# A change to a kernel

A Trainium2 kernel in Tile. Each change is traced through the code before it is run; then its result is given, and at the end why.

## The inputs

From the reference program:

~~~python
D_MODEL = 1024
BATCH = 1
SEQ = 512
DEPTH = 1
D_MIX = D_MODEL
N_HEADS = 8
N_KV_HEADS = 2
HEAD_DIM = 64
D_ATTN = N_HEADS * HEAD_DIM
D_KV = N_KV_HEADS * HEAD_DIM
WINDOW = 128
BLOCK = 128
D_GMLP = D_MIX - D_ATTN
CHUNK = 128
N_GMLP_GROUPS = 8
GMLP_GROUP_DIM = D_GMLP // N_GMLP_GROUPS
D_IN = D_ATTN + 2 * D_KV + 2 * D_GMLP
N_EXPERTS = 16
CAPACITY_FACTOR = 2
D_FF_EXPERT = 2816
EPS = 1e-6
MASK_VALUE = -1e30
kernel_name = "hymba_ec_hybrid_encoder_block"
_drawn_inputs = setup_inputs
def setup_inputs(seed: int = 0) -> dict:
    key = jax.random.key(seed)
    ks = jax.random.split(key, 24)
    nrm = jax.random.normal
    L, D = DEPTH, D_MODEL
    return {
        "x": nrm(ks[0], (BATCH, SEQ, D), jnp.float32),
        "c": nrm(ks[1], (BATCH, D), jnp.float32),
        "w_ada": nrm(ks[2], (L, D, 6 * D), jnp.float32) * (0.5 * D ** -0.5),
        "b_ada": 0.01 * nrm(ks[3], (L, 6 * D), jnp.float32),
        "norm_pre_mix": 1.0 + 0.1 * nrm(ks[4], (L, D), jnp.float32),
        "norm_post_mix": 1.0 + 0.1 * nrm(ks[5], (L, D), jnp.float32),
        "w_in": nrm(ks[6], (L, D, D_IN), jnp.float32) * D ** -0.5,
        "sink": 0.5 * nrm(ks[7], (L, N_HEADS), jnp.float32),
        "sgu_ln_g": 1.0 + 0.1 * nrm(ks[8], (L, D_GMLP), jnp.float32),
        "sgu_ln_b": 0.01 * nrm(ks[9], (L, D_GMLP), jnp.float32),
        "w_s": nrm(ks[10], (L, N_GMLP_GROUPS, CHUNK, CHUNK), jnp.float32) * CHUNK ** -0.5,
        "b_s": 1.0 + 0.1 * nrm(ks[11], (L, N_GMLP_GROUPS, CHUNK), jnp.float32),
        "norm_out_attn": 1.0 + 0.1 * nrm(ks[12], (L, D_ATTN), jnp.float32),
        "norm_out_gmlp": 1.0 + 0.1 * nrm(ks[13], (L, D_GMLP), jnp.float32),
        "w_out": nrm(ks[14], (L, D_MIX, D), jnp.float32) * D_MIX ** -0.5,
        "norm_pre_ffn": 1.0 + 0.1 * nrm(ks[15], (L, D), jnp.float32),
        "norm_post_ffn": 1.0 + 0.1 * nrm(ks[16], (L, D), jnp.float32),
        "w_router": nrm(ks[17], (L, D, N_EXPERTS), jnp.float32) * D ** -0.5,
        "w_gate": nrm(ks[18], (L, N_EXPERTS, D, D_FF_EXPERT), jnp.float32) * D ** -0.5,
        "w_up": nrm(ks[19], (L, N_EXPERTS, D, D_FF_EXPERT), jnp.float32) * D ** -0.5,
        "w_down": nrm(ks[20], (L, N_EXPERTS, D_FF_EXPERT, D), jnp.float32) * D_FF_EXPERT ** -0.5,
    }
def setup_inputs(seed=0):
    import zlib
    import numpy as np
    out = dict(_drawn_inputs(seed))
    spreads = {}
    factors = {'sink': 6.305, 'sgu_ln_b': 17.039}
    for name, (base, spread) in spreads.items():
        noise = np.random.default_rng([zlib.crc32(name.encode()), seed]).standard_normal(out[name].shape)
        drawn = base * np.exp(spread * noise) if base else spread * noise
        out[name] = __import__('jax').numpy.asarray(drawn.astype(out[name].dtype))
    for name, factor in factors.items():
        out[name] = (out[name] * factor).astype(out[name].dtype)
    return out
~~~

## The kernel

This version passes the check below. Parts that the changes do not touch are left out, as marked.

~~~python
from contextlib import ExitStack
import concourse.bass as bass
import concourse.tile as tile
from concourse import mybir
from concourse._compat import with_exitstack
F32 = mybir.dt.float32
F32R = mybir.dt.float32r
BF16 = mybir.dt.bfloat16
I32 = mybir.dt.int32
AF = mybir.ActivationFunctionType
OP = mybir.AluOpType
P = 128
S, D = 512, 1024
NB = S // P
KD = D // P
NH, NKV, HD = 8, 2, 64
DA = NH * HD
DKV = NKV * HD
DG = D - DA
NG = 8
DIN = DA + 2 * DKV + 2 * DG
NE = 16
FF = 2816
FH = FF // 2
CAP = 2 * S // NE
EPS = 1e-6
N1, N2 = 6, 3
RPAD = 248
_SET = dict(dynamic_dma_scratch_size=1024)
NJ = FH // P
LAG = 2
WPL = {0: 1, 1: 5, 2: 3, 3: 0}
ORDER = (0, 0, 0, 1, 2, 3)
SEQ = "d0 m1 q0 d1 m2 d2 m3 q1 d3 m4 q2 d4 m5 q3 d5 m6 q4 d6 m7 a0 q5 d7 a1 q6 a2 q7 a3"
U0 = 2
GS, RS = 20, 20
M3 = (10, 11, 12, 13, 15)
GV = 7
AE = (5, 11, 13)
YC = (10, 12, 14, 17)
HIP = (1, 3, 5, 7)
ZC = (7, 9, 11, 13)
XC = (13, 15, 17, 21)
OWS = (8, 9, 6, 7)
TINY = 2.0 ** -126
ALPHA = (2 / 3) ** 0.2
GUESS = 520466879.0
@with_exitstack
def encoder_block(ctx, tc, x, c, w_ada, b_ada, norm_pre_mix, norm_post_mix, w_in, sink, sgu_ln_g,
# ... lines 50 to 52 left out
    cp = ctx.enter_context(tc.tile_pool(name="cp", bufs=1))
    rs = ctx.enter_context(tc.tile_pool(name="rs", bufs=2))
    ps = ctx.enter_context(tc.tile_pool(name="ps", bufs=8, space=bass.MemoryType.PSUM))
    def phase(name, side, bufs=1):
        st = ExitStack()
        return st, st.enter_context(tc.tile_pool(name=name, bufs=bufs, side=side, reuse_waits="tile"))
# ... lines 59 to 61 left out
    def slot(shape, name="s"):
        return sl.tile([P] + shape, F32, name=name, tag="slot")
    def place(i, shape, dt, name):
        return cp.tile([P] + shape, dt, name=name, tag=f"place{i}")
    def bank(name="b"):
        return ps.tile([P, 512], F32, name=name, tag="bank")
    def rows_of(ap):
        return ap.rearrange("(k p) f -> p k f", p=P)
    def by_row(v):
        return v.rearrange("(k p) -> k p", p=P)
    prm = ea.tile([P, 2, P], F32, name="prm")
    prm2 = ea.tile([12, 2 * P], F32, name="prm2")
    col, prows = {}, {}
    def params(i, lst):
        row = 0
        for nm, ap, n in lst:
            nc.sync.dma_start(prm[row:row + n, i], ap)
            col[nm] = (i, row)
            row += n
        prows[i] = row
        return row
    np0 = params(0, (("c", by_row(c[0]), 8), ("ba", by_row(b_ada[0]), 48), ("npm", by_row(norm_pre_mix[0]), 8)))
    x_sb = cp.tile([P, NB, D], F32, name="x_sb")
# ... lines 85 to 96 left out
    def load_gu(s, i):
        lo = 1280 if s == "g" else 768
        t = slot([4, 512], name="wi") if i else place("gu".index(s), [4, 512], F32, "wi")
        nc.sync.dma_start(t, rows_of(w_in[0, i * 512:(i + 1) * 512, lo:lo + 512]))
        w_gu[s, i] = t
    def more_loads():
# ... lines 103 to 110 left out
        nsink = at.tile([P, NH], F32, name="nsink")
        nc.sync.dma_start(nsink, sink.to_broadcast([P, NH]))
        wr = cp.tile([P, KD, NE], F32, name="wr")
# ... lines 114 to 117 left out
        sgu = ea.tile([P, 2 * D], F32, name="sgu")
# ... lines 119 to 121 left out
    def load_wst():
        nonlocal wst
        wst = slot([NG, P], name="wst")
        nc.sync.dma_start(wst, w_s[0].rearrange("g t s -> t g s"))
    wsT = lng = lnb = wst = nsink = wr = None
    ident = cp.tile([P, P], F32, name="ident")
# ... lines 128 to 130 left out
    ones = cp.tile([P, 9], F32, name="ones")[:, 0:1]
    nc.gpsimd.memset(ones, 1.0)
    iota64 = cp.tile([P, CAP], F32, name="iota64")
    nc.gpsimd.iota(iota64, pattern=[[1, CAP]], base=0, channel_multiplier=0,
                   allow_small_or_imprecise_dtypes=True)
    before = cp.tile([P, 3 * P + S], BF16, name="before")
# ... lines 137 to 139 left out
    dist = at.tile([P, 3 * P], BF16, name="dist")
    qs = cp.tile([P, 4], F32, name="qs")
    for h in range(NH):
        nc.gpsimd.memset(qs[h // 4 * 64:h // 4 * 64 + 64, h % 4:h % 4 + 1], -HD ** -0.5 * 2.0 ** (h + 1))
    wsp = cp.tile([P, KD, 32], F32, name="wsp")
    nc.gpsimd.memset(wsp, 0.0)
    fold = cp.tile([P, NE], F32, name="fold")
    def t2k(shape, dt=F32, name="t2"):
        return ea.tile([P] + shape, dt, name=name, tag="t2", bufs=3)
    def make_dist():
        d, neg = t2k([3 * P]), t2k([3 * P])
        nc.gpsimd.iota(d, pattern=[[1, 3 * P]], base=-P, channel_multiplier=-1,
                       allow_small_or_imprecise_dtypes=True)
        nc.gpsimd.tensor_scalar(neg, d, -1.0, 0.0, op0=OP.mult, op1=OP.add)
        nc.vector.tensor_tensor(dist, d, neg, op=OP.max)
        nc.gpsimd.affine_select(out=dist, in_=dist, compare_op=OP.is_ge, fill=256e30, base=0,
                                pattern=[[1, 3 * P]], channel_multiplier=-1)
        nc.gpsimd.affine_select(out=dist, in_=dist, compare_op=OP.is_ge, fill=256e30, base=2 * P,
                                pattern=[[-1, 3 * P]], channel_multiplier=1)
    def rsqrt(dst, h, n):
        i = rs.tile([P, n], I32, name="rs_i", tag=f"rs_i{min(n, 2)}", bufs=2 if n == 1 else 1)
        nc.vector.tensor_scalar(i, h.bitcast(I32), -0.5, GUESS, op0=OP.mult, op1=OP.add)
        y = i.bitcast(F32)
        t = rs.tile([P, n], F32, name="rs_t", tag=f"rs_t{min(n, 2)}", bufs=2 if n == 1 else 1)
        def square():
            if n == 1:
                nc.vector.scalar_tensor_tensor(t, y, h, y, op0=OP.mult, op1=OP.mult)
            else:
                nc.vector.tensor_tensor(t, y, y, op=OP.mult)
                nc.vector.tensor_tensor(t, t, h, op=OP.mult)
        square()
        p = rs.tile([P, n], F32, name="rs_p", tag=f"rs_y{min(n, 2)}")
        nc.vector.scalar_tensor_tensor(p, t, 5 / 3 / ALPHA ** 2, t, op0=OP.add, op1=OP.mult)
        z = rs.tile([P, n], F32, name="rs_y", tag=f"rs_y{min(n, 2)}")
        nc.vector.scalar_tensor_tensor(z, p, 1.25 / ALPHA ** 4, y, op0=OP.add, op1=OP.mult)
        y = z
        square()
        nc.vector.scalar_tensor_tensor(dst, t, 1.5, y, op0=OP.add, op1=OP.mult)
    def sumsq(dst, src, junk):
        nc.scalar.activation(junk, src, AF.Square, accum_out=dst)
    pc = [cp.tile([P, n], F32, name=f"pc{i}") for i, n in enumerate((64, 64))]
    def pcol(nm, k, n=1):
        i, r = col[nm]
        return pc[i][:, r + k:r + k + n]
    def param_cols(i, n):
        p = bank("pp")
        nc.tensor.transpose(p[:, :n], prm[:n, i], ident[:n, :n])
        nc.vector.tensor_copy(pc[i][:, :n], p[:, :n])
    param_cols(0, np0)
    cs = cp.tile([P, 8], F32, name="cs")
    nc.scalar.activation(cs, pcol("c", 0, 8), AF.Exp, scale=-1.0)
    nc.vector.tensor_scalar(cs, cs, 1.0, None, op0=OP.add)
    nc.vector.reciprocal(cs, cs)
    nc.vector.tensor_tensor(cs, cs, pcol("c", 0, 8), op=OP.mult)
    nc.vector.tensor_scalar(pcol("ba", 8, 8), pcol("ba", 8, 8), 1.0, None, op0=OP.add)
    pp = cp.tile([P, 2, 12], F32, name="pp2")
    def pair_cols():
        p = bank("pp")
        for i in range(2):
            nc.tensor.transpose(p[:, i * 12:(i + 1) * 12], prm2[:, i::2], ident[:12, :12])
        nc.vector.tensor_copy(pp, p[:, :24].rearrange("p (i r) -> p i r", i=2))
        nc.vector.tensor_scalar(pp[:, :, 4:8], pp[:, :, 4:8], 1.0, None, op0=OP.add)
    junk = ea.tile([P, D], BF16, name="junk")
    ssx = cp.tile([P, NB], F32, name="ssx")
    rx = cp.tile([P, NB], F32, name="rx")
    xT = [place(i, [4, S], F32, "xT") for i in range(2)]
    rxb = ea.tile([P, S], F32, name="rxb")
    def x_cols(b):
        for i in range(2):
            p = bank()
            for k in range(4):
                kk = i * 4 + k
                nc.tensor.transpose(p[:, k * P:(k + 1) * P], x_sb[:, b, kk * P:(kk + 1) * P], ident)
            o, v = xT[i][:, :, b * P:(b + 1) * P], p.rearrange("p (k t) -> p k t", k=4)
            if b < NB - 1:
                nc.vector.tensor_copy(o, v)
            else:
                nc.scalar.activation(o, v, AF.Copy)
    def x_rsqrt(b0, b1):
        v = ssx[:, b0:b1]
        nc.vector.tensor_scalar(v, v, -0.5 / D, -0.5 * EPS, op0=OP.mult, op1=OP.add)
        rsqrt(rx[:, b0:b1], v, b1 - b0)
    def x_norm():
        p = bank("rxp")
        for b in range(NB):
            nc.tensor.transpose(p[:, b * P:(b + 1) * P], rx[:, b:b + 1].to_broadcast([P, P]), ident)
        nc.scalar.activation(rxb, p, AF.Copy)
    s1 = cp.tile([P, 8], F32, name="s1")
    sh1 = cp.tile([P, 8], F32, name="sh1")
    hhp = [place(i, [2, S], F32R, "hh") for i in "az"] + [place(3, [4, S], F32R, "hh")]
    hlp = [place(4 + i, [4, S], F32R, "hl") for i in range(2)]
    hh = [hhp[k // 2][:, k % 2] if k < 4 else hhp[2][:, k - 4] for k in range(KD)]
    hl = [hlp[k // 4][:, k % 4] for k in range(KD)]
    def mod_rows(pm, col, w, n, first, last):
        for j in range(4):
            o = pm[32 * j:32 * j + 32, :n]
            if len(w.shape) == 4:
                o = o.rearrange("p (q w) -> p q w", q=w.shape[2])
            nc.tensor.matmul(o, col.to_broadcast([P, 32]), w[:, j], start=first, stop=last, tile_position=(0, 32 * j))
    def mod_cols(rows, n):
        pt = bank("pt")
        for q in range(n // P):
            nc.tensor.transpose(pt[:, q * P:(q + 1) * P], rows[:, q * P:(q + 1) * P], ident)
        return pt[:, :n].rearrange("p (q j z) -> p q j z", j=4, z=32)[:, :, :, 0]
    def mod1_rows(k):
# ... lines 245 to 250 left out
        rows = rs.tile([P, P], F32, name="rows", bufs=1)
        nc.vector.tensor_copy(rows, pm[:, :P])
        m = mod_cols(rows, P)[:, 0]
        ms = rs.tile([P, 2], F32, name="ms")
        nc.vector.reduce_sum(ms, m.rearrange("p (s r) -> p s r", s=2), axis=mybir.AxisListType.X)
        mod1_end(k, ms[:, 0:1], ms[:, 1:2])
    def mod1_end(k, shift, scale):
        nc.vector.scalar_tensor_tensor(s1[:, k:k + 1], scale, pcol("ba", 8 + k), pcol("npm", k), op0=OP.add, op1=OP.mult)
        nc.vector.tensor_tensor(sh1[:, k:k + 1], shift, pcol("ba", k), op=OP.add)
    def modulate(k):
        hf = t2k([S])
        nc.vector.scalar_tensor_tensor(hf, xT[k // 4][:, k % 4], s1[:, k:k + 1], rxb, op0=OP.mult, op1=OP.mult)
        nc.scalar.activation(hh[k], hf, AF.Identity, bias=sh1[:, k:k + 1])
        nc.vector.scalar_tensor_tensor(hl[k], hf, sh1[:, k:k + 1], hh[k].bitcast(F32), op0=OP.add, op1=OP.subtract)
    def wparts():
        return (ea.tile([P, 640], F32R, name="wh", bufs=3), ea.tile([P, 640], F32R, name="wl", bufs=3))
    def split(hi, lo, src):
        nc.scalar.activation(hi, src, AF.Copy)
        nc.gpsimd.tensor_tensor(lo, src, hi.bitcast(F32), op=OP.subtract)
    def mm3(o, ah, al, bh, bl, start, stop):
        nc.tensor.matmul(o, ah, bh, start=start, stop=False)
        nc.tensor.matmul(o, ah, bl, start=False, stop=False)
        nc.tensor.matmul(o, al, bh, start=False, stop=stop)
    qkp = [bank("qkp") for _ in range(6)]
    def qkv(k):
        w = wq[k][1]
        wh, wl = wparts()
        vh, vl = wparts()
        split(wh[:, :512].rearrange("p (j g d) -> p g j d", g=2, j=4),
              wl[:, :512].rearrange("p (j g d) -> p g j d", g=2, j=4),
              w[:, :512].rearrange("p (g j d) -> p g j d", g=2, j=4))
        split(vh[:, :256], vl[:, :256], w[:, 512:])
        for m in range(6):
            h, l, c0 = (wh, wl, m * P) if m < 4 else (vh, vl, (m - 4) * P)
            mm3(qkp[m], h[:, c0:c0 + P], l[:, c0:c0 + P], hh[k], hl[k], k == 0, k == KD - 1)
    G0 = cp.tile([P, D], F32, name="G0")
    mods = cp.tile([P, 4, 8], F32, name="mods")
    g1c, sh2, s2, g2c = (mods[:, i] for i in range(4))
    rb = cp.tile([P, NE], F32, name="rb")
    acc = {}
    def mod2(i, kk):
        t = slot([2, D], name="ada2")
        nc.sync.dma_start(t, ada[:, 2 * kk:2 * kk + 2, 2 + i])
        if kk == 0:
            acc[i] = (ea if i < 2 else at).tile([P, D], F32, name="racc")
        for r in range(2):
            k = 2 * kk + r
            if k == 0:
                nc.vector.tensor_scalar(acc[i], t[:, r], cs[:, k:k + 1], None, op0=OP.mult)
            else:
                nc.vector.scalar_tensor_tensor(acc[i], t[:, r], cs[:, k:k + 1], acc[i], op0=OP.mult, op1=OP.add)
    def mod2_sum(i):
        pm = bank("pm2")
        pairs = i in (1, 2)
        mod_rows(pm, ones, acc[i].rearrange("p (j w q) -> p j q w", j=4, q=2) if pairs else
                 acc[i].rearrange("p (j w) -> p j w", j=4), 256, True, True)
        nc.scalar.activation(acc[i][:, :256], pm[:, :256], AF.Copy)
    def mod2_cols(i):
        if i < 2:
# ... lines 310 to 312 left out
        mv = mods[:, i].rearrange("p (j q) -> p q j", j=4)
        nc.vector.tensor_tensor(mv, m, pp[:, :, 4 * (i - 1):4 * i] if pairs else
                                pcol("ba", 16 + 8 * i, 8).rearrange("p (j q) -> p q j", j=4), op=OP.add)
        if i == 0:
            nc.vector.tensor_tensor(g1c, g1c, pcol("pom", 0, 8), op=OP.mult)
            spread(G0, g1c)
        elif i == 2:
            nc.vector.tensor_tensor(mv, mv, pp[:, :, 8:12], op=OP.mult)
            pb = bank("pb")
            for k in range(KD):
                mod_rows(pb, sh2[:, k:k + 1], wr[:, k:k + 1].to_broadcast([P, 4, NE]), NE, k == 0, k == KD - 1)
            nc.vector.tensor_scalar(rb, pb[:, :NE], -1.0, None, op0=OP.mult)
            nc.vector.scalar_tensor_tensor(wsp[:, :, :NE], wr, -1.0, s2.unsqueeze(2).to_broadcast([P, KD, NE]),
                                           op0=OP.mult, op1=OP.mult)
        elif i == 3:
            nc.vector.tensor_tensor(g2c, g2c, pcol("pof", 0, 8), op=OP.mult)
    def spread(dst, cols):
        for i in range(2):
            p = bank("spr")
            for k in range(4):
                kk = i * 4 + k
                nc.tensor.matmul(p[:, k * P:(k + 1) * P], cols[:, kk:kk + 1].to_broadcast([P, P]), ident,
                                 start=True, stop=True)
            nc.scalar.activation(dst[:, i * 512:(i + 1) * 512], p, AF.Copy)
    for b in range(NB):
        sumsq(ssx[:, b:b + 1], x_sb[:, b], junk)
        if b == NB - 1:
            x_rsqrt(0, NB)
        x_cols(b)
    def emit(what, k):
        if what == "m":
            mod1_rows(k)
        elif what == "d":
            modulate(k)
        elif what == "q":
            if k == KD - 1:
                for i in range(2):
                    p = bank()
                    for g in range(4):
                        nc.tensor.transpose(p[:, g * P:(g + 1) * P], wst[:, i * 4 + g], ident)
                    nc.scalar.activation(wsT[:, i * 4:(i + 1) * 4], p.rearrange("p (g t) -> p g t", g=4), AF.Copy)
            qkv(k)
            if k == 0:
# ... lines 356 to 360 left out
            elif k == 6:
                load_gu("g", 1)
        else:
            mod2(0, k)
    emit("m", 0)
# ... lines 366 to 370 left out
    pair_cols()
    nc.vector.tensor_scalar(nsink, nsink, -1.0, None, op0=OP.mult)
    nc.vector.tensor_tensor(fold, ident[:, 0:16], ident[:, 32:48], op=OP.add)
    for j in (2, 3):
        nc.vector.tensor_tensor(fold, fold, ident[:, 32 * j:32 * j + 16], op=OP.add)
    qk = at.tile([P, 5, S], F32, name="qk")
    qT, kT = qk[:, 0:4], qk[:, 4]
    nc.vector.tensor_copy(kT, qkp[4])
    for m in range(4):
        nc.scalar.activation(qT[:, m], qkp[m], AF.Copy, scale=qs[:, m:m + 1])
    v_sb = at.tile([P, NB, DKV], F32, name="v_sb")
    vT = t2k([S])
# ... lines 383 to 386 left out
    def attn_scores(n, j):
        k0, k1 = max(0, n - 1), min(NB, n + 2)
        w = (k1 - k0) * P
        off = (k0 - n + 1) * P
        pr = at.tile([P, 2, 3 * P + 1], F32, name="pr", bufs=LAG + 2)
        nc.gpsimd.tensor_copy(pr[:, :, w], nsink.rearrange("p (g j) -> p j g", j=4)[:, j])
        m = rs.tile([P, 2], F32, name="am", bufs=3)
        dn = rs.tile([P, 2], F32, name="dn", bufs=3)
        for g in range(2):
            h = g * 4 + j
            sp = bank("sp")
            nc.tensor.matmul(sp[:, :w], qT[g * 64:(g + 1) * 64, j, n * P:(n + 1) * P],
                             kT[g * 64:(g + 1) * 64, k0 * P:k1 * P], start=True, stop=True)
            nc.vector.tensor_tensor_reduce(out=pr[:, g, :w], in0=sp[:, :w], in1=dist[:, off:off + w],
                                           scale=2.0 ** -(h + 1), scalar=nsink[:, h:h + 1], op0=OP.add, op1=OP.min,
                                           accum_out=m[:, g:g + 1])
            nc.scalar.activation(pr[:, g, :w + 1], pr[:, g, :w + 1], AF.Exp, bias=m[:, g:g + 1], scale=-1.0,
                                 accum_out=dn[:, g:g + 1])
        nc.vector.reciprocal(dn, dn)
        for g in range(2):
            nc.gpsimd.tensor_scalar(pr[:, g, :w], pr[:, g, :w], dn[:, g:g + 1], 0.0, op0=OP.mult, op1=OP.add)
        probs[n, j] = pr
    pTs = {}
    def attn_out(n, j):
        k0, k1 = max(0, n - 1), min(NB, n + 2)
        nk = k1 - k0
        if j == 0 or (n, j) == (NB - 1, 2):
            po[n, j] = bank("po")
        else:
            po[n, j] = po[n, j - 1]
        for g in range(2):
            if j % 2 == 0:
                pTs[g] = at.tile([P, 3, 2, P], F32, name="pT", tag="pT", bufs=2)
            pt = bank("ptr")
            for i in range(nk):
                nc.tensor.transpose(pt[:, i * P:(i + 1) * P], probs[n, j][:, g, i * P:(i + 1) * P], ident)
            o, v = pTs[g][:, :nk, j % 2], pt[:, :nk * P].rearrange("p (i q) -> p i q", i=nk)
            if g:
                nc.vector.tensor_copy(o, v)
            else:
                nc.scalar.activation(o, v, AF.Copy)
        if j % 2:
            for i in range(nk):
                for g in range(2):
                    nc.tensor.matmul(po[n, j][g * HD:(g + 1) * HD, (j - 1) * P:(j + 1) * P],
                                     v_sb[:, k0 + i, g * HD:(g + 1) * HD], pTs[g][:, i].rearrange("p j q -> p (j q)"),
                                     start=(i == 0), stop=(i == nk - 1))
    mix = {}
    def mix_parts(b, i):
        if (b, i) not in mix:
            mix[b, i] = place("az"[i], [2, 4 * P], F32R, "mix")
        return mix[b, i][:, 0], mix[b, i][:, 1]
    sqs, pva = {}, {}
    rav = cp.tile([P, 3, NB], F32, name="rav")
    ra, rz, vg = (rav[:, i] for i in range(3))
    def attn_end(n, j0, j1):
        mh, ml = mix_parts(n, 0)
        c, p = slice(j0 * P, j1 * P), po[n, j0]
        nc.scalar.activation(mh[:, c], p[:, c], AF.Copy)
        nc.vector.tensor_tensor(ml[:, c], p[:, c], mh[:, c].bitcast(F32), op=OP.subtract)
        if j0 == 0:
            sqs[n] = at.tile([P, S], F32, name="sq") if n < NB - 1 else place("z", [S], F32, "sq")
        nc.scalar.activation(sqs[n][:, c], p[:, c], AF.Square)
    def attn_var(n):
        sq = sqs[n]
        p = bank("pva")
        for j in range(4):
            nc.tensor.matmul(p[:, 0:1], sq[:, j * P:(j + 1) * P], ones, start=(j == 0), stop=(j == 3))
        v = rs.tile([P, 1], F32, name="vv")
        nc.vector.tensor_scalar(v, p[:, 0:1], -0.5 / DA, -0.5 * EPS, op0=OP.mult, op1=OP.add)
        rsqrt(ra[:, n:n + 1], v, 1)
    def gate_norm():
        mv = rs.tile([P, NB, 2], F32, name="mv", bufs=1)
        for b in range(NB):
            st = rs.tile([P, 6], F32, name="st")
# ... lines 462 to 464 left out
        h = rs.tile([P, NB], F32, name="hv", bufs=1)
        nc.vector.tensor_scalar(h, mv[:, :, 1], EPS, -0.5, op0=OP.add, op1=OP.mult)
        r = rs.tile([P, NB], F32, name="rln", bufs=1)
# ... lines 468 to 471 left out
    def spatial():
        for g in range(0, NG, 2):
            pz = bank("pz")
            for r in range(2):
                nc.tensor.matmul(pz[:, r * 256:(r + 1) * 256], wsT[:, g + r], vn[:, :, (g + r) * 64:(g + r + 1) * 64],
                                 start=True, stop=True)
            for r in range(2):
                u = us[0][:, :, (g + r) * 64:(g + r + 1) * 64]
                nc.vector.scalar_tensor_tensor(u, pz[:, r * 256:(r + 1) * 256].rearrange("p (b c) -> p b c", b=NB),
                                               pcol("bs", g + r), u, op0=OP.add, op1=OP.mult)
    def gmlp_var():
        for b in range(NB):
            sumsq(vg[:, b:b + 1], us[0][:, b], ow.tile([P, S], BF16, name="jk"))
        nc.vector.tensor_scalar(vg, vg, -0.5 / DG, -0.5 * EPS, op0=OP.mult, op1=OP.add)
        rsqrt(rz, vg, NB)
    def gmlp_cols(b):
        z = us[0][:, b]
        p = bank("mx")
        for k in range(4):
            nc.tensor.transpose(p[:, k * P:(k + 1) * P], z[:, k * P:(k + 1) * P], ident)
        mh, ml = mix_parts(b, 1)
        nc.scalar.activation(mh, p, AF.Copy)
        nc.vector.tensor_tensor(ml, p, mh.bitcast(F32), op=OP.subtract)
    pacc = {}
    def unit(s, k):
        if k == 0:
            pacc[s] = [bank("p" + s) for _ in range(NB)]
        wh, wl = (w[:, :512] for w in wparts())
        split(wh, wl, w_gu[s, k // 4][:, k % 4])
        for b in range(NB):
            t = slice(b * P, (b + 1) * P)
            mm3(pacc[s][b], hh[k][:, t], hl[k][:, t], wh, wl, k == 0, k == KD - 1)
    def v_rows():
        pv = bank("pv")
        for b in range(NB):
            nc.tensor.transpose(pv[:, b * P:(b + 1) * P], vT[:, b * P:(b + 1) * P], ident)
        nc.vector.tensor_copy(v_sb.rearrange("p b d -> p (b d)"), pv)
    def gelu(s, dst):
        for b in range(NB):
            nc.scalar.activation(dst[:, b], pacc[s][b], AF.Gelu_apprx_tanh)
    for k in range(KD):
        unit("g", k)
        if k == 0:
            v_rows()
        mod2(1 + k // 4, k % 4)
        if k == 2:
            mod2_cols(0)
        if k in (0, 3):
            load_gu("u", k // 3)
    gelu("g", vn)
    for k in range(U0):
        unit("u", k)
        if k == 0:
            mod2_cols(1)
            gate_norm()
    wo = {}
    def out_weights(kk):
        t = slot([2, D], name="wo")
        if kk < 2:
            for g in range(2):
                r0 = g * 256 + kk * P
                nc.sync.dma_start(t[g * HD:(g + 1) * HD], w_out[0, r0:r0 + P, :].rearrange("(j d) f -> d j f", d=HD))
        else:
            nc.sync.dma_start(t, rows_of(w_out[0, kk * 256:(kk + 1) * 256, :]))
        for r in range(2):
            k = kk * 2 + r
            g = pcol("noa", k) if k < 4 else pcol("nog", k - 4)
            if k in WPL:
                w = place(WPL[k], [2, D], F32R, "wo")
                pieces = [(w[:, 0], w[:, 1], slice(0, D))]
                wo[k] = [(w[:, 0, c], w[:, 1, c]) for c in (slice(0, S), slice(S, D))]
            elif k < KD - 1:
                w = wz[k - 4]
                pieces = [(w[:, :D], w[:, D:2 * D], slice(0, D))]
                wo[k] = [(w[:, c:c + S], w[:, D + c:D + c + S]) for c in (0, S)]
            else:
                w = [t[:, 2 * D:2 * D + S] for t in wz] + [ow.tile([P, S], F32R, name="wz7")]
                wo[k] = [(w[0], w[1]), (w[2], w[3])]
                pieces = [(w[0], w[1], slice(0, S)), (w[2], w[3], slice(S, D))]
            for hi, lo, c in pieces:
                if k in HIP:
                    nc.gpsimd.tensor_scalar(hi, t[:, r, c], g, 0.0, op0=OP.mult, op1=OP.add)
                else:
                    nc.scalar.activation(hi, t[:, r, c], AF.Copy, scale=g)
                nc.vector.scalar_tensor_tensor(lo, t[:, r, c], g, hi.bitcast(F32), op0=OP.mult, op1=OP.subtract)
    aff = cp.tile([P, NB, NE], F32, name="aff")
    afs = cp.tile([P, NB, NE], F32, name="afs")
    r2 = cp.tile([P, NB], F32, name="r2")
    pyb, ty, ssy = {}, {}, {}
    def project(b, hf, k0, k1):
        i = k0 // 4
        if k0 % 4 == 0:
            pyb[b, i, hf] = bank("py")
        p = pyb[b, i, hf]
        mh, ml = mix_parts(b, i)
        for k in range(k0, k1):
            wh, wl = wo[k][hf]
            t = slice(k % 4 * P, (k % 4 + 1) * P)
            mm3(p, mh[:, t], ml[:, t], wh, wl, k % 4 == 0, k % 4 == 3)
    def project_z(b, hf):
        project(b, hf, 4, KD)
        ty[b, hf] = ow.tile([P, S], F32, name="ty", bufs=2) if hf else us[0][:, b]
        nc.scalar.activation(ty[b, hf], pyb[b, 1, hf], AF.Copy, scale=rz[:, b:b + 1])
    def residual(b, hf):
        if hf == 0:
            ssy[b] = rs.tile([P, 2], F32, name="ss")
        ss, t = ssy[b], ty[b, hf]
        nc.vector.scalar_tensor_tensor(t, pyb[b, 0, hf], ra[:, b:b + 1], t, op0=OP.mult, op1=OP.add)
        sumsq(ss[:, hf:hf + 1], t, ow.tile([P, S], BF16, name="jk"))
        if b == NB - 1:
            ty[b, hf] = us[0][:, hf]
        nc.vector.tensor_tensor(ty[b, hf], t, G0[:, hf * 512:(hf + 1) * 512], op=OP.mult)
        if hf == 0:
            nc.vector.tensor_scalar(ss[:, 0:1], ss[:, 0:1], -0.5 / D, -0.5 * EPS, op0=OP.mult, op1=OP.add)
            return
        v = rs.tile([P, 1], F32, name="vv")
        nc.vector.scalar_tensor_tensor(v, ss[:, 1:2], -0.5 / D, ss[:, 0:1], op0=OP.mult, op1=OP.add)
        r = rs.tile([P, 1], F32, name="rr", bufs=4)
        rsqrt(r, v, 1)
        for h in range(2):
            xb = x_sb[:, b, h * 512:(h + 1) * 512]
            done["x2"] = nc.vector.scalar_tensor_tensor(xb, ty[b, h], r, xb, op0=OP.mult, op1=OP.add)
    done = {}
    def keep_warm(m, n):
        with tc.issue_after(m.ins):
            p = bank("warm")
            for _ in range(n):
                nc.tensor.matmul(p, before[:, :P], before[:, :S], start=True, stop=True)
    hTs, lts = {}, {}
    def x2_cols(b):
        xb = x_sb[:, b]
        jk = ow.tile([P, S], BF16, name="jk")
        hTs[b] = hT = ow.tile([P, KD, P], F32, name="hT")
        ss = rs.tile([P, 2], F32, name="ss", tag="ss2")
        for i in range(2):
            sumsq(ss[:, i:i + 1], xb[:, i * S:(i + 1) * S], jk)
        for i in range(2):
            p = bank("ph")
            for k in range(4):
                c0 = (2 * i + k // 2) * 2 * P
                nc.tensor.transpose(p[:, k * P:(k + 1) * P], xb[:, c0 + k % 2:c0 + 2 * P:2], ident)
            pv = p.rearrange("p (k t) -> p k t", k=4)
            if i:
                nc.vector.tensor_copy(hT[:, 4:8], pv)
            else:
                nc.scalar.activation(hT[:, 0:4], pv, AF.Copy)
        nc.vector.tensor_scalar(ss[:, 0:1], ss[:, 0:1], -0.5 / D, -0.5 * EPS, op0=OP.mult, op1=OP.add)
        v = rs.tile([P, 1], F32, name="vv")
        nc.vector.scalar_tensor_tensor(v, ss[:, 1:2], -0.5 / D, ss[:, 0:1], op0=OP.mult, op1=OP.add)
        rsqrt(r2[:, b:b + 1], v, 1)
    def logits(b):
        hT = hTs[b]
        pl = bank("pl")
        for r in range(2):
            for j in range(4):
                nc.tensor.matmul(pl[32 * j:32 * j + 32, :P], wsp[:, 4 * r + j], hT[:, 4 * r + j], start=(r == 0),
                                 stop=(r == 1), tile_position=(0, 32 * j))
        lts[b] = rs.tile([P, P], F32, name="rows", bufs=1)
        nc.scalar.activation(lts[b], pl[:, :P], AF.Copy)
    def affinity(b):
        pl2 = bank("pl2")
        m = nc.tensor.matmul(pl2[:, :NE], lts[b], fold, start=True, stop=True)
        if b == NB - 1:
            keep_warm(m, 6)
        lg = rs.tile([P, NE], F32, name="lg")
        nc.vector.scalar_tensor_tensor(lg, pl2[:, :NE], r2[:, b:b + 1], rb, op0=OP.mult, op1=OP.add)
        mx = rs.tile([P, 1], F32, name="mx")
        m = nc.vector.tensor_reduce(mx, lg, axis=mybir.AxisListType.X, op=OP.min)
        sm = rs.tile([P, 1], F32, name="sm")
        nc.scalar.activation(lg, lg, AF.Exp, bias=mx, scale=-1.0, accum_out=sm)
        if b == NB - 1:
            rank_part(1, m)
        nc.vector.reciprocal(sm, sm)
        m = nc.vector.tensor_scalar(afs[:, b], lg, sm, 2.0 ** 24, op0=OP.mult, op1=OP.mult)
        if b == NB - 1:
            rank_part(2, m)
        nc.vector.tensor_scalar(aff[:, b], lg, sm, None, op0=OP.mult)
    us.append(place(4, [NB, DG], F32, "us"))
    todo, ow, closeO, closeW, s2p, wz = {}, None, None, None, None, []
    def at_step(i, *fs):
        todo.setdefault(i, []).extend(fs)
    def swap():
        nonlocal ow, closeO, s2p, closeW
        closeE.close()
        closeW, s2p = phase("s2p", "left", N2)
        closeO, ow = phase("outw", "left")
        wz.extend(s2p.tile([P, FF], F32R, name="wz", tag="slot") for _ in range(3))
    for k in range(U0, KD):
        at_step(k - U0, (unit, "u", k))
    at_step(4, (mod2_sum, 2))
    at_step(5, (mod2_cols, 2))
    at_step(KD - U0, (gelu, "u", us[0]), (spatial,), (swap,))
    at_step(GV, (gmlp_var,))
    for k in range(4):
# ... lines 666 to 669 left out
    for n in range(NB):
# ... lines 671 to 673 left out
        if n < NB - 1:
# ... lines 675 to 677 left out
            at_step(AE[n], (attn_end, n, 0, 4))
        else:
            at_step(y0 - 1, (attn_end, n, 0, 2))
            at_step(y0, (attn_end, n, 2, 4), (project, n, 0, 0, 2), (attn_var, n), (project, n, 1, 0, 2))
            at_step(y0 + 1, (project, n, 0, 2, 4), (project, n, 1, 2, 4))
            at_step(y0 + 2, (residual, n, 0))
            at_step(y0 + 3, (residual, n, 1))
        for i, f in enumerate(((x2_cols, n), (logits, n), (affinity, n))):
            at_step(XC[n] + i, f)
    def gate2():
        nonlocal t3, G1
        t3 = place(3, [2048], F32, "ex")
        G1 = t3[:, D:]
        spread(G1, g2c)
    def rank_cols():
        p, r = bank("rt"), rs.tile([P, NB], F32, name="part", bufs=1)
        for b in range(NB - 1):
            nc.tensor.transpose(p[:, b * P:(b + 1) * P], afs[:, b, 0:1].to_broadcast([P, P]), ident)
        part.extend((p, r))
        rank_part(0, done["x2"])
    def rank_part(b, m):
        p, r = part
        o = (NB - 1 - b) * P
        with tc.issue_after(m.ins):
            nc.vector.scalar_tensor_tensor(us[0][:, 2 + b % 2, :3 * P], p[:, :3 * P], afs[:, b, 0:1], before[:, o:o + 3 * P],
                                           op0=OP.subtract, op1=OP.is_gt, accum_out=r[:, b:b + 1])
    t3 = G1 = None
    part = []
    at_step(GS, (gate2,))
    at_step(RS, (rank_cols,))
    for i in range(4 * NB + LAG + 8):
        if i < 16:
            attn_scores(i // 4, i % 4)
        if LAG <= i < LAG + 16:
            attn_out((i - LAG) // 4, (i - LAG) % 4)
        for f, *a in todo.get(i, ()):
            f(*a)
        if i == LAG + 15:
            closeA.close()
    for c in (closeO, closeW, closeS):
        c.close()
    wp = [ctx.enter_context(tc.tile_pool(name=f"w{i}", bufs=n, side=side, reuse_waits="tile"))
          for i, (n, side) in enumerate(((3, "left"), (1, "left"), (1, "right"), (1, "left")))]
    w4 = ctx.enter_context(tc.tile_pool(name="w4", bufs=1, side="right", reuse_waits="tile"))
    w5 = ctx.enter_context(tc.tile_pool(name="w5", bufs=1, side="right", reuse_waits="tile"))
    nch = [0]
    CH = 2 * FF
    def chunk(ap, shape=(2 * FF,), cuts=(0, 2 * FF)):
        i = nch[0] % len(ORDER)
        nch[0] += 1
        n = ORDER[i]
        t = wp[n].tile([P, 2 * FF + RPAD] if n == 2 else [P] + list(shape), F32, name="w", tag="slot")
        if n == 2:
            t = t[:, :shape[0]]
        for c0, c1 in zip(cuts, cuts[1:]):
            nc.sync.dma_start(t[:, c0:c1], ap[:, c0:c1])
        return t
    t0 = place(4, [2048], F32, "ex")
    t2, t4 = (place(i, [2 * S], F32, "ex") for i in "az")
# ... lines 737 to 741 left out
    XS, GC, OT, Y, rk = {}, {}, {}, [], {}
    def ranks(e, p, dst, rows, c0, c1, junk):
        for b in rows:
            o = (NB - 1 - b) * P
            nc.vector.scalar_tensor_tensor(junk[:, :c1 - c0], p[:, c0:c1], afs[:, b, e:e + 1],
                                           before[:, o + c0:o + c1], op0=OP.subtract, op1=OP.is_gt,
                                           accum_out=dst[:, b:b + 1])
            yield b
    def aff_rows(e, p, blocks):
        for b in blocks:
            m = nc.tensor.transpose(p[:, b * P:(b + 1) * P], afs[:, b, e:e + 1].to_broadcast([P, P]), ident)
        return m
    def route(e):
        rk[e] = rank = rs.tile([P, NB], F32, name="rank")
        def pick(b):
            nc.vector.tensor_scalar(ohr[:, b], iota64, rank[:, b:b + 1], r2[:, b:b + 1], op0=OP.is_equal, op1=OP.mult)
# ... lines 758 to 789 left out
    def route_back(e):
# ... lines 791 to 797 left out
        gc = rs.tile([P, 1], F32, name="gc")
# ... lines 799 to 806 left out
    NW = [512, 512, FH - 1024]
    CUTS = (0, FH + 512, 2 * FH + 1024, 2 * FF)
    MORD = (0, 2, 1, 3)
    def in_places(ap):
        out = []
        for i, (c0, c1) in zip((0, 1, 5), zip(CUTS, CUTS[1:])):
            t = place(i, [2048], F32, "w")
            nc.sync.dma_start(t[:, :c1 - c0], ap[:, c0:c1])
            out.append((t, c0, c1))
        return out
    def pair(w, e, j):
        return w[0, e, MORD[j] * 2 * P:(MORD[j] + 1) * 2 * P, :].rearrange("(p i) f -> p (i f)", i=2)
    def loads(e, w):
        for j in range(4):
            yield [(chunk(pair(w, e, j)), 0, 2 * FF)]
    def first_loads():
# ... lines 823 to 825 left out
        t = w4.tile([P, FF], F32, name="w")
# ... lines 827 to 829 left out
        for t in (w5.tile([P, FH - 1024], F32, name="w"), G0, hid):
# ... lines 831 to 834 left out
        u.append([(chunk(pair(w_up, 0, 3)), 0, 2 * FF)])
        return iter(g), iter(u)
    def up_proj(e, its):
        pb = [bank("pf") for _ in range(3)]
        for j, parts in enumerate(its):
            for i in range(2):
                for n in range(3):
                    for h in range(2):
                        o = i * FF + h * FH + n * 512
                        t, c0 = next((t, c0) for t, c0, c1 in parts if c0 <= o < c1)
                        nc.tensor.matmul(pb[n][h * 64:(h + 1) * 64, :NW[n]], XS[e][:, 2 * MORD[j] + i],
                                         t[:, o - c0:o - c0 + NW[n]], start=(j == 0 and i == 0),
                                         stop=(j == 3 and i == 1))
        return pb
    hT = oe = None
    def hidden(e, between):
        nonlocal hT, oe
        gates, ups = first if e == 0 else (loads(e, w_gate), loads(e, w_up))
        pg = up_proj(e, gates)
        for n in range(3):
            nc.scalar.activation(hid[:, n * 512:n * 512 + NW[n]], pg[n][:, :NW[n]], AF.Silu)
        between()
        pu = up_proj(e, ups)
        if e == 0:
            t1 = place(5, [2048], F32, "ex")
            hT, oe = t1[:, :FH].rearrange("p (j t) -> p j t", j=NJ), t1[:, 1536:2048]
        for n in range(3):
            hs = hid[:, n * 512:n * 512 + NW[n]]
            nc.vector.tensor_tensor(hs, pu[n][:, :NW[n]], hs, op=OP.mult)
        hv = hid.rearrange("p (c j) -> p j c", j=NJ)
        for j0 in range(0, NJ, 4):
            n = min(4, NJ - j0)
            p = bank("pht")
            for j in range(n):
                nc.tensor.transpose(p[:, j * P:(j + 1) * P], hv[:, j0 + j], ident)
            nc.scalar.activation(hT[:, j0:j0 + n], p.rearrange("p (j t) -> p j t", j=4)[:, :n], AF.Copy)
    def y_part(b, h):
        return Y[b // 2][:, b % 2, h * 512:(h + 1) * 512]
    def expert(e, between):
        hidden(e, between)
        pd = bank("pd")
        down(e, pd)
        nc.vector.tensor_scalar(oe, pd, GC[e], None, op0=OP.mult)
        if e == 0:
            Y.extend(place(i, [2, D], F32, "y") for i in range(2))
        for b in range(NB):
            for dh in range(2):
                p = bank("pys")
                nc.tensor.matmul(p, OT[e][dh * 64:(dh + 1) * 64, b * P:(b + 1) * P], oe[dh * 64:(dh + 1) * 64, :],
                                 start=True, stop=True)
                yb = y_part(b, dh)
                if e == 0:
                    nc.vector.tensor_copy(yb, p)
                else:
                    nc.vector.tensor_tensor(yb, p, yb, op=OP.add)
    def down(e, pd, pieces=1):
        nk = NJ * D // CH
        for h in range(2):
            wd = w_down[0, e, h * FH:(h + 1) * FH, :].rearrange("(p j) d -> p (j d)", j=NJ)
            for q in range(nk):
                n = pieces if h else 1
                cuts = [min(CH, -(-CH // 512 // n) * 512 * i) for i in range(n + 1)]
                t = chunk(wd[:, q * CH:(q + 1) * CH], (CH,), cuts)
                for o in range(0, CH, 512):
                    j, dh = divmod((q * CH + o) // 512, 2)
                    nc.tensor.matmul(pd[dh * 64:(dh + 1) * 64, :], hT[:, j, h * CAP:(h + 1) * CAP], t[:, o:o + 512],
                                     start=(h == 0 and j == 0), stop=(h == 1 and j == NJ - 1))
    def last_expert(e):
        gap = t0[:, FH:1536]
        gt = gap[:, 0:2 * NB].rearrange("p (b n) -> p b n", n=2)
# ... lines 905 to 909 left out
        def between():
            nc.vector.tensor_tensor(oh, iota64.unsqueeze(1).to_broadcast([P, NB, CAP]),
                                    rk[e].unsqueeze(2).to_broadcast([P, NB, CAP]), op=OP.is_equal)
            nc.gpsimd.tensor_copy(oh2, oh.unsqueeze(2).to_broadcast([P, NB, 2, CAP]))
            nc.vector.tensor_copy(gt[:, :, 0], aff[:, :, e])
            pg = bank("pgc")
            for b in range(NB):
                nc.tensor.matmul(pg[:, 0:2], oh2[:, b].rearrange("p a c -> p (a c)"), gt[:, b],
                                 start=(b == 0), stop=(b == NB - 1))
            nc.vector.tensor_copy(tg, pg[:, 0:2])
            nc.vector.tensor_copy(fd, tg[:, 1:2])
            nc.vector.tensor_scalar(fd[64:], tg[64:, 1:2], 1.0, None, op0=OP.add)
            nc.vector.tensor_copy(idx, fd)
            for dst, src in ((Yc, lambda b, c: Y[b // 2][:, b % 2, c]), (Xc, lambda b, c: x_sb[:, b, c])):
                pc_ = bank("pcr")
                for b in range(NB):
                    for h in range(2):
                        nc.tensor.matmul(pc_[h * CAP:(h + 1) * CAP, :], oh[:, b], src(b, slice(h * S, (h + 1) * S)),
                                         start=(b == 0), stop=(b == NB - 1))
                nc.scalar.activation(dst, pc_, AF.Copy)
            for h in range(2):
                nc.gpsimd.tensor_copy(G1c[h * 64:(h + 1) * 64], G1[h * 64:(h + 1) * 64, h * S:(h + 1) * S])
                nc.vector.tensor_tensor(fold2[:, h * 64:(h + 1) * 64], ident[:, :64], ident[:, 64:], op=OP.add)
            ssf = rs.tile([P, 2, NB], F32, name="ssf")
            for b in range(NB):
                for h in range(2):
                    sumsq(ssf[:, h, b:b + 1], y_part(b, h), scr)
            v = rs.tile([P, NB], F32, name="vf")
            nc.vector.tensor_tensor(v, ssf[:, 0], ssf[:, 1], op=OP.add)
            nc.vector.tensor_scalar(v, v, -0.5 / D, -0.5 * EPS, op0=OP.mult, op1=OP.add)
            r = rs.tile([P, NB], F32, name="rf")
            rsqrt(r, v, NB)
            for b in range(NB):
                f = Y[b // 2][:, b % 2]
                nc.gpsimd.tensor_tensor(f, f, G1, op=OP.mult)
                nc.vector.scalar_tensor_tensor(f, f, r[:, b:b + 1], x_sb[:, b], op0=OP.mult, op1=OP.add)
        hidden(e, between)
        pd = bank("pd")
# ... lines 948 to 952 left out
        ss = rs.tile([P, 1], F32, name="ss", tag="ss1")
# ... lines 954 to 957 left out
        v = rs.tile([P, 1], F32, name="vv")
        nc.vector.tensor_scalar(v, pv[:, 0:1], -0.5 / D, -0.5 * EPS, op0=OP.mult, op1=OP.add)
        r = rs.tile([P, 1], F32, name="rr", bufs=4)
# ... lines 961 to 969 left out
_INS = ['x', 'c', 'w_ada', 'b_ada', 'norm_pre_mix', 'norm_post_mix', 'w_in', 'sink', 'sgu_ln_g', 'sgu_ln_b',
        'w_s', 'b_s', 'norm_out_attn', 'norm_out_gmlp', 'w_out', 'norm_pre_ffn', 'norm_post_ffn', 'w_router',
        'w_gate', 'w_up', 'w_down']
_OUTS = [((1, 512, 1024), 'float32')]
def kernel(**inputs):
# ... lines 975 to 981 left out
    for name in _INS:
        a = _np.ascontiguousarray(inputs[name])
        arrays[f"in_{name}_dram"] = a
        args.append(nc.dram_tensor(f"in_{name}_dram", a.shape, _mybir.dt.from_np(a.dtype), kind="ExternalInput").ap())
    for i, (shape, dtype) in enumerate(_OUTS):
        dt = _mybir.dt.from_np(_np.dtype(dtype))
        args.append(nc.dram_tensor(f"out_{i}_dram", shape, dt, kind="ExternalOutput").ap())
# ... lines 989 to 994 left out
~~~

## The check

Each version is built for the chip and then run in the instruction-level simulator with its race detector on. The run must end, and the outputs must be finite and agree with the reference within bounds. A version can fail by a data race, a semaphore race, a deadlock, NaN or inf, wrong values, a read of memory that it has not written, or a refusal by the build. The simulator fills memory that was never written with NaN and refuses most reads of bytes that still belong to an earlier tile. Tile gives a tile its slot at its first write; tiles of one tag take their slots in the order in which the code first writes them, while other ready work may be reordered; a deadlock over slots is found when the kernel is built.

## Change 1, to the kernel above

~~~diff
--- before.py
+++ after.py
@@ -1,4 +1,4 @@
-from contextlib import ExitStack
+from contextlib import ExitStack, nullcontext
 import concourse.bass as bass
 import concourse.tile as tile
 from concourse import mybir
@@ -176,7 +176,7 @@
         square()
         nc.vector.scalar_tensor_tensor(dst, t, 1.5, y, op0=OP.add, op1=OP.mult)
     def sumsq(dst, src, junk):
-        nc.scalar.activation(junk, src, AF.Square, accum_out=dst)
+        return nc.scalar.activation(junk, src, AF.Square, accum_out=dst)
     pc = [cp.tile([P, n], F32, name=f"pc{i}") for i, n in enumerate((64, 64))]
     def pcol(nm, k, n=1):
         i, r = col[nm]
@@ -187,7 +187,7 @@
         nc.vector.tensor_copy(pc[i][:, :n], p[:, :n])
     param_cols(0, np0)
     cs = cp.tile([P, 8], F32, name="cs")
-    nc.scalar.activation(cs, pcol("c", 0, 8), AF.Exp, scale=-1.0)
+    done = {"exp": nc.scalar.activation(cs, pcol("c", 0, 8), AF.Exp, scale=-1.0)}
     nc.vector.tensor_scalar(cs, cs, 1.0, None, op0=OP.add)
     nc.vector.reciprocal(cs, cs)
     nc.vector.tensor_tensor(cs, cs, pcol("c", 0, 8), op=OP.mult)
@@ -326,14 +326,15 @@
                                            op0=OP.mult, op1=OP.mult)
         elif i == 3:
             nc.vector.tensor_tensor(g2c, g2c, pcol("pof", 0, 8), op=OP.mult)
-    def spread(dst, cols):
+    def spread(dst, cols, after=None):
         for i in range(2):
             p = bank("spr")
             for k in range(4):
                 kk = i * 4 + k
                 nc.tensor.matmul(p[:, k * P:(k + 1) * P], cols[:, kk:kk + 1].to_broadcast([P, P]), ident,
                                  start=True, stop=True)
-            nc.scalar.activation(dst[:, i * 512:(i + 1) * 512], p, AF.Copy)
+            with tc.issue_after(after.ins) if after else nullcontext():
+                nc.scalar.activation(dst[:, i * 512:(i + 1) * 512], p, AF.Copy)
     for b in range(NB):
         sumsq(ssx[:, b:b + 1], x_sb[:, b], junk)
         if b == NB - 1:
@@ -400,8 +401,9 @@
             nc.vector.tensor_tensor_reduce(out=pr[:, g, :w], in0=sp[:, :w], in1=dist[:, off:off + w],
                                            scale=2.0 ** -(h + 1), scalar=nsink[:, h:h + 1], op0=OP.add, op1=OP.min,
                                            accum_out=m[:, g:g + 1])
-            nc.scalar.activation(pr[:, g, :w + 1], pr[:, g, :w + 1], AF.Exp, bias=m[:, g:g + 1], scale=-1.0,
-                                 accum_out=dn[:, g:g + 1])
+            with tc.issue_after(done["gelu"].ins):
+                done["exp"] = nc.scalar.activation(pr[:, g, :w + 1], pr[:, g, :w + 1], AF.Exp, bias=m[:, g:g + 1],
+                                                   scale=-1.0, accum_out=dn[:, g:g + 1])
         nc.vector.reciprocal(dn, dn)
         for g in range(2):
             nc.gpsimd.tensor_scalar(pr[:, g, :w], pr[:, g, :w], dn[:, g:g + 1], 0.0, op0=OP.mult, op1=OP.add)
@@ -507,8 +509,9 @@
             nc.tensor.transpose(pv[:, b * P:(b + 1) * P], vT[:, b * P:(b + 1) * P], ident)
         nc.vector.tensor_copy(v_sb.rearrange("p b d -> p (b d)"), pv)
     def gelu(s, dst):
-        for b in range(NB):
-            nc.scalar.activation(dst[:, b], pacc[s][b], AF.Gelu_apprx_tanh)
+        with tc.issue_after(done["exp"].ins):
+            for b in range(NB):
+                done["gelu"] = nc.scalar.activation(dst[:, b], pacc[s][b], AF.Gelu_apprx_tanh)
     for k in range(KD):
         unit("g", k)
         if k == 0:
@@ -577,7 +580,7 @@
             ssy[b] = rs.tile([P, 2], F32, name="ss")
         ss, t = ssy[b], ty[b, hf]
         nc.vector.scalar_tensor_tensor(t, pyb[b, 0, hf], ra[:, b:b + 1], t, op0=OP.mult, op1=OP.add)
-        sumsq(ss[:, hf:hf + 1], t, ow.tile([P, S], BF16, name="jk"))
+        done["sq"] = sumsq(ss[:, hf:hf + 1], t, ow.tile([P, S], BF16, name="jk"))
         if b == NB - 1:
             ty[b, hf] = us[0][:, hf]
         nc.vector.tensor_tensor(ty[b, hf], t, G0[:, hf * 512:(hf + 1) * 512], op=OP.mult)
@@ -591,7 +594,6 @@
         for h in range(2):
             xb = x_sb[:, b, h * 512:(h + 1) * 512]
             done["x2"] = nc.vector.scalar_tensor_tensor(xb, ty[b, h], r, xb, op0=OP.mult, op1=OP.add)
-    done = {}
     def keep_warm(m, n):
         with tc.issue_after(m.ins):
             p = bank("warm")
@@ -688,11 +690,12 @@
         nonlocal t3, G1
         t3 = place(3, [2048], F32, "ex")
         G1 = t3[:, D:]
-        spread(G1, g2c)
+        spread(G1, g2c, done["sq"])
     def rank_cols():
         p, r = bank("rt"), rs.tile([P, NB], F32, name="part", bufs=1)
         for b in range(NB - 1):
-            nc.tensor.transpose(p[:, b * P:(b + 1) * P], afs[:, b, 0:1].to_broadcast([P, P]), ident)
+            m = nc.tensor.transpose(p[:, b * P:(b + 1) * P], afs[:, b, 0:1].to_broadcast([P, P]), ident)
+        keep_warm(m, 5)
         part.extend((p, r))
         rank_part(0, done["x2"])
     def rank_part(b, m):
@@ -708,9 +711,9 @@
     for i in range(4 * NB + LAG + 8):
         if i < 16:
             attn_scores(i // 4, i % 4)
-        if LAG <= i < LAG + 16:
-            attn_out((i - LAG) // 4, (i - LAG) % 4)
-        for f, *a in todo.get(i, ()):
+        outs = [(attn_out, (i - LAG) // 4, (i - LAG) % 4)] if LAG <= i < LAG + 16 else []
+        work = todo.get(i, [])
+        for f, *a in work + outs if i < KD - U0 else outs + work:
             f(*a)
         if i == LAG + 15:
             closeA.close()
@@ -853,7 +856,8 @@
         pg = up_proj(e, gates)
         for n in range(3):
             nc.scalar.activation(hid[:, n * 512:n * 512 + NW[n]], pg[n][:, :NW[n]], AF.Silu)
-        between()
+        if e:
+            between()
         pu = up_proj(e, ups)
         if e == 0:
             t1 = place(5, [2048], F32, "ex")
@@ -873,7 +877,7 @@
     def expert(e, between):
         hidden(e, between)
         pd = bank("pd")
-        down(e, pd)
+        down(e, pd, between=None if e else between)
         nc.vector.tensor_scalar(oe, pd, GC[e], None, op0=OP.mult)
         if e == 0:
             Y.extend(place(i, [2, D], F32, "y") for i in range(2))
@@ -887,11 +891,13 @@
                     nc.vector.tensor_copy(yb, p)
                 else:
                     nc.vector.tensor_tensor(yb, p, yb, op=OP.add)
-    def down(e, pd, pieces=1):
+    def down(e, pd, pieces=1, between=None):
         nk = NJ * D // CH
         for h in range(2):
             wd = w_down[0, e, h * FH:(h + 1) * FH, :].rearrange("(p j) d -> p (j d)", j=NJ)
             for q in range(nk):
+                if between and h and q == 0:
+                    between()
                 n = pieces if h else 1
                 cuts = [min(CH, -(-CH // 512 // n) * 512 * i) for i in range(n + 1)]
                 t = chunk(wd[:, q * CH:(q + 1) * CH], (CH,), cuts)
~~~

### Trace

1. The hunks, in order:
- Import: adds `nullcontext`.
- `sumsq`: now returns its instruction.
- `cs` exponential: stored as `done["exp"]`; `done` is created here.
- `spread`: optional order edge on the two ScalarE copies out of the `spr` banks.
- `attn_scores`: each Exp goes behind `done["gelu"]` and replaces `done["exp"]`.
- `gelu`: four activations go behind `done["exp"]`; the last becomes `done["gelu"]`.
- `residual`: stores `done["sq"]`. The old `done = {}` is removed.
- `gate2`: passes `done["sq"]`.
- `rank_cols`: keeps the last transpose and adds `keep_warm(m, 5)`, one more `bank` tile.
- Main loop: for `i < KD - U0`, the `todo` work runs before `attn_out`; otherwise after it.
- `hidden`, `expert`, `down`: expert 0's `between()` moves to the second half of `down`.

2. The names. `done` is now bound before `attn_scores`, `gelu`, `residual` and `rank_cols` run. All of them only assign keys, so no `nonlocal` is needed. `gelu("g", vn)` runs before the main loop, so `done["gelu"]` exists at `attn_scores(0, 0)`. At that `gelu`, `done["exp"]` is the `cs` activation. Every key is present on first use.

3. Can the Exp/Gelu edges form a cycle? At i=0 to 5 each Exp follows the last "g" Gelu. At i=6 `attn_scores(1, 2)` is traced first, then `(gelu, "u", us[0])` takes that step's last Exp as predecessor. Exps from i=7 on follow the "u" Gelu. Every edge points from an earlier traced instruction to a later one.

Slots might still close a loop. The four `pacc["u"]` banks stay held until the "u" Gelu, and the Exp in front of it needs two `sp` banks. With `po` that makes seven of eight. The `pr` tile of i=6 is the seventh with `bufs=LAG + 2` = 4. It needs the third tile back, whose reader is `attn_out(0, 2)` at i=4, traced earlier. Traced order supplies every slot, so no deadlock appears here.

4. The loop reorder: `for f, *a in work + outs if i < KD - U0 else outs + work:`. `KD - U0` is 8 − 2 = 6, so steps 0 to 5 run work first. `outs` starts at i = LAG = 2:
- i=2: `attn_out(0, 0)`, which creates `po[0, 0] = bank("po")`.
- i=3: `attn_out(0, 1)`, j odd, matmuls into columns `(j - 1) * P:(j + 1) * P` = 0:256.
- i=4: `attn_out(0, 2)`, j even, fills `pTs` only.
- i=5: `attn_out(0, 3)`, matmuls into columns 256:512.

Which work at steps 0 to 5 depends on these? Units `u` for k = 2 to 7 use `pacc["u"]`, `hh`, `hl` and `wparts`. `mod2_sum(2)` at 4 and `mod2_cols(2)` at 5 use `acc` and their own banks. None of those touch `po`.

5. `at_step(AE[n], (attn_end, n, 0, 4))` is printed, under `if n < NB - 1`. `AE = (5, 11, 13)`, so for n = 0 the step is 5. Step 5 satisfies `i < 6`. Is `attn_end(0, 0, 4)` therefore traced before `attn_out(0, 3)`? `work` holds the `todo` entries of step 5, and `outs` holds `(attn_out, 0, 3)`, since (5 − 2) // 4 = 0 and (5 − 2) % 4 = 3. `work + outs` puts `attn_end` first. The old loop called `attn_out` first.

6. What does it read? `c, p = slice(j0 * P, j1 * P), po[n, j0]` gives columns 0:512 of `po[0, 0]`. `nc.scalar.activation(mh[:, c], p[:, c], AF.Copy)` reads all 512 columns on 128 partitions; the subtract and the Square read them again.

The only earlier writers of that tile are the j=1 matmuls: two partition halves g = 0, 1, columns 0:256. Columns 256:512 get their first write from `attn_out(0, 3)`, later in the trace.

Could the `start` flag of the j=1 matmuls cover the rest? The Trainium skill's PSUM page says `first_mm` clears bits over the bank and leaves the data, so unwritten columns keep old bytes. Could scheduling rescue the read? Tile derives dependences from traced accesses. With the read traced first, the later matmul becomes a write after read and is held behind it. The read is thus ordered ahead of the write on every schedule.

7. What is in those columns? `bank` tiles share eight slots of tag `bank`. More than eight have been used by then: two in `param_cols`, eight in `x_cols`, six `qkp`, and others. The physical bank has had earlier tiles, so half of `po[0, 0]` holds bytes of an earlier tile, or NaN if those columns were never filled. Either way the simulator meets a read of bytes that this tile has not written.

8. The other n. AE[1] = 11 and AE[2] = 13 fall in the `outs + work` branch. `attn_out(1, 3)` runs at i=9 and `attn_out(2, 3)` at i=13, with `attn_end(2)` after it at 13. For n = 3 the steps are past 6. Only n = 0 is broken.

9. `gate2` at step 20. Assuming the unprinted `y0` is `YC[3]` = 17, `residual(3, 1)` also lands on step 20 and is registered earlier, so `done["sq"]` is set. The definition of `y0` is in omitted lines. In any case earlier blocks set the key, and the edge points forward.

10. `keep_warm(m, 5)` in `rank_cols`. `m` is the last of three transposes. The `warm` bank is written by five matmuls from `before`, a BF16 tile filled in setup, each with `start=True`, and nobody reads it. `rt` stays live for `rank_part`, and the added tile frees after its own matmuls.

11. `between` in `down`. For expert 0 it runs once, at h=1, q=0; other experts still call it in `hidden`, and `down` gets `None`. The bodies of `route` and `route_back` are partly left out, so their interplay with expert 0's tiles cannot be settled from printed lines. Any fault there in the run comes later than step 5 of the main loop.

12. Weighing. The certain fault is `attn_end(0, 0, 4)` reading columns 256:512 of `po[0, 0]` before `attn_out(0, 3)` writes them. It is met on every schedule, before anything in the expert phase. It is not a race, because Tile orders the pair, only the wrong way round. No build-time cycle was found. The expected first failure is a refused read of unwritten or stale PSUM; NaN, or wrong values from old bank data, would be the weaker alternatives.

Verdict before the run: it reads memory that it has not written, or goes out of bounds (chance of passing: 3 in 100).

### Result

The version read memory that it had not written, or went out of bounds.

~~~text
RuntimeError: Attempt to read data for psum tensor po_1153 (id: 58) accessed memory that's potentially conflicting with
  - pg_774 (line 67, id: 40)
~~~

## Trying a fix

Steps 5 and 6 found it: `po_1153` is `po[0, 0]`, whose columns 256:512 `attn_end(0, 0, 4)` reads before `attn_out(0, 3)` writes them. Their bytes still belong to `pg_774`, a `pacc["g"]` bank. Only `attn_end` must follow `outs`.

~~~diff
--- before.py
+++ after.py
@@ -714,5 +714,5 @@
         outs = [(attn_out, (i - LAG) // 4, (i - LAG) % 4)] if LAG <= i < LAG + 16 else []
         work = todo.get(i, [])
-        for f, *a in work + outs if i < KD - U0 else outs + work:
+        for f, *a in sorted(work + outs, key=lambda s: s[0] is attn_end) if i < KD - U0 else outs + work:
             f(*a)
         if i == LAG + 15:
~~~

The sort is stable and its key is true only for `attn_end`, so step 5 traces the unit and `mod2_cols(2)`, then `attn_out(0, 3)`, then `attn_end(0, 0, 4)`. All 512 columns are written before the read. Steps 0 to 4 keep the new order. No tile is added. The main risks are a slot cycle and a second fault in the moved `between()`, whose left-out bodies were never reached. Chance of passing: 86 in 100.

The patched version passed the check.

The pass confirms that tracing `attn_end` after `attn_out(0, 3)` cures the refused read in the simulator; the patched version was not run on a chip. The patch gives up only `attn_end`'s place ahead of `outs`. `AE[0]` = 6 is another place to mend, untested. The forecast's "never reached" holds for the run alone, since the build had traced `between()`. Its list for step 5 leaves open entries from left-out lines.

## Why change 1 failed

The deciding rule, that the simulator refuses most reads of bytes that still belong to an earlier tile, comes from the check and the message. Before the change, calling `attn_out` ahead of the `todo` work protected these lines. A chip would be harmed too (not run): the code orders the read first, and the Trainium skill's PSUM page says `first_mm` clears bits, not data, so stale sums would enter `mix`.

The trace in hindsight. Step 5 decided it, and steps 6 and 7 carried it to the stale columns.

Step 2 is false in "All of them only assign keys": `attn_scores` and `gelu` also read `done`, and `rank_cols` reads `done["x2"]` and assigns none. The conclusion about `nonlocal` still stands.

The result settles step 7's alternative: the bytes belonged to an earlier tile. The refusal came in the run, so the build had ended without the slot deadlock that step 3 looked for and without the missing key that step 9 looked for. It does not settle steps 10 and 11 for the failing version, whose run ended earlier. The patched version keeps all the edges between Exp and Gelu of step 3, the edge of step 9, the extra warm matmuls and the moved `between()`, so these pass in the simulator there. Step 9 rested on a guessed `y0`, step 10 on left-out writes of `before`, and step 11 on partly unseen bodies.

To carry over. When a loop is changed to run scheduled work ahead of its producers, list every entry of the affected steps and check that all the bytes it reads of each tile are written by calls traced earlier, including any part written in that same step.
